# A change to a kernel

A Trainium2 kernel in raw Bass. Each change is traced through the code before it is run; then its result is given, and at the end why.

## The inputs

From the reference program:

~~~python
D_MODEL = 2048
BATCH = 1
SEQ = 256
DEPTH = 2
N_A_LAYERS = DEPTH // 2
N_B_LAYERS = DEPTH - N_A_LAYERS
SSM_EXPAND = 2
D_INNER = SSM_EXPAND * D_MODEL
SSM_HEADDIM = 64
N_SSM_HEADS = D_INNER // SSM_HEADDIM
N_SSM_GROUPS = 8
HEADS_PER_GROUP = N_SSM_HEADS // N_SSM_GROUPS
D_STATE = 128
CONV_W = 4
SSD_CHUNK = 128
GN = N_SSM_GROUPS * D_STATE
CONV_DIM = D_INNER + 2 * GN
D_IN_PROJ = D_INNER + CONV_DIM + N_SSM_HEADS
HEAD_DIM = 64
N_Q_HEADS = D_MODEL // HEAD_DIM
N_KV_HEADS = 8
Q_PER_KV = N_Q_HEADS // N_KV_HEADS
WINDOW = 128
KV_WIDTH = N_KV_HEADS * HEAD_DIM
ROPE_THETA = 10000.0
ATTN_SCALE = 1.0 / math.sqrt(HEAD_DIM)
D_FF = 4 * D_MODEL
DEEPNORM_ALPHA = (2.0 * DEPTH) ** 0.25
DEEPNORM_BETA = (8.0 * DEPTH) ** -0.25
LN_EPS = 1e-5
RMS_EPS = 1e-5
kernel_name = 'yoco_ssd_swa_sink_hybrid'
_drawn_inputs = setup_inputs
def setup_inputs(seed: int = 0) -> dict:
    key = jax.random.key(seed)
    ks = jax.random.split(key, 20)
    f32 = jnp.float32
    nrm = lambda k, shape, scale: jax.random.normal(k, shape, f32) * scale
    x = jax.random.normal(ks[0], (BATCH, SEQ, D_MODEL), f32)
    a_w_in = nrm(ks[1], (N_A_LAYERS, D_MODEL, D_IN_PROJ), D_MODEL ** -0.5)
    a_conv_w = nrm(ks[2], (N_A_LAYERS, CONV_W, CONV_DIM), CONV_W ** -0.5)
    a_conv_b = nrm(ks[3], (N_A_LAYERS, CONV_DIM), 0.02)
    dt0 = jnp.exp(jax.random.uniform(ks[4], (N_A_LAYERS, N_SSM_HEADS), f32,
                                     math.log(1e-3), math.log(1e-1)))
    a_dt_bias = dt0 + jnp.log(-jnp.expm1(-dt0))
    a_A_log = jnp.log(jax.random.uniform(ks[5], (N_A_LAYERS, N_SSM_HEADS), f32, 1.0, 16.0))
    a_D = 1.0 + nrm(ks[6], (N_A_LAYERS, N_SSM_HEADS), 0.1)
    a_norm_w = 1.0 + nrm(ks[7], (N_A_LAYERS, D_INNER), 0.02)
    a_w_out = nrm(ks[8], (N_A_LAYERS, D_INNER, D_MODEL), DEEPNORM_BETA * D_INNER ** -0.5)
    kv_w = jnp.concatenate([
        nrm(ks[9], (D_MODEL, KV_WIDTH), D_MODEL ** -0.5),
        nrm(ks[10], (D_MODEL, KV_WIDTH), DEEPNORM_BETA * D_MODEL ** -0.5)], axis=1)
    b_w_q = nrm(ks[11], (N_B_LAYERS, D_MODEL, N_Q_HEADS * HEAD_DIM), D_MODEL ** -0.5)
    b_sinks = nrm(ks[12], (N_B_LAYERS, N_Q_HEADS), 0.5)
    b_w_o = nrm(ks[13], (N_B_LAYERS, N_Q_HEADS * HEAD_DIM, D_MODEL),
                DEEPNORM_BETA * (N_Q_HEADS * HEAD_DIM) ** -0.5)
    mlp_w1 = nrm(ks[14], (DEPTH, D_MODEL, D_FF), DEEPNORM_BETA * D_MODEL ** -0.5)
    mlp_w2 = nrm(ks[15], (DEPTH, D_FF, D_MODEL), DEEPNORM_BETA * D_FF ** -0.5)
    ln_g = 1.0 + nrm(ks[16], (DEPTH, 2, D_MODEL), 0.02)
    ln_b = nrm(ks[17], (DEPTH, 2, D_MODEL), 0.02)
    return {'x': x, 'a_w_in': a_w_in, 'a_conv_w': a_conv_w, 'a_conv_b': a_conv_b,
            'a_dt_bias': a_dt_bias, 'a_A_log': a_A_log, 'a_D': a_D, 'a_norm_w': a_norm_w,
            'a_w_out': a_w_out, 'kv_w': kv_w, 'b_w_q': b_w_q, 'b_sinks': b_sinks,
            'b_w_o': b_w_o, 'mlp_w1': mlp_w1, 'mlp_w2': mlp_w2, 'ln_g': ln_g, 'ln_b': ln_b}
def setup_inputs(seed=0):
    import zlib
    import numpy as np
    out = dict(_drawn_inputs(seed))
    spreads = {}
    factors = {'a_conv_b': 6.149, 'a_norm_w': 23.728, 'b_sinks': 29.712}
    for name, (base, spread) in spreads.items():
        noise = np.random.default_rng([zlib.crc32(name.encode()), seed]).standard_normal(out[name].shape)
        drawn = base * np.exp(spread * noise) if base else spread * noise
        out[name] = __import__('jax').numpy.asarray(drawn.astype(out[name].dtype))
    for name, factor in factors.items():
        out[name] = (out[name] * factor).astype(out[name].dtype)
    return out
~~~

## The kernel

This version passes the check below. Parts that the changes do not touch are left out, as marked.

~~~python
from collections import defaultdict
from contextlib import contextmanager
import numpy as np
import concourse.bass as bass
from concourse import mybir
F32 = mybir.dt.float32
F32R = mybir.dt.float32r
ACT = mybir.ActivationFunctionType
ALU = mybir.AluOpType
AX = mybir.AxisListType
P = 128
T = 256
NH = T // P
D = 2048
KT = D // P
DI = 4096
NG = 8
GH = 8
HD = 64
GW = GH * HD
DS = 128
NHD = NG * GH
# ... lines 23 to 26 left out
BLK = 512
# ... lines 28 to 31 left out
COL_Z, COL_XS, COL_B, COL_C, COL_DT = 0, DI, 2 * DI, 2 * DI + NG * DS, 2 * DI + 2 * NG * DS
CH = 1024
RAW = 4
RING = 8
# ... lines 36 to 38 left out
V_CONV, V_NORM, V_LNG, V_LNB, V_SINK, V_HEAD, V_END = 0, 240, 272, 336, 400, 432, 624
# ... lines 40 to 47 left out
OUTPUT_PIECES = [(h, slice(c, c + BLK)) for h in range(NH) for c in range(0, D, BLK)]
# ... lines 49 to 53 left out
    def step(self, sem):
        return 16 if sem in self.by_dma else 1
    def up(self, sem):
        self.n[sem] += 1
        return self.step(sem)
    def now(self, sem, back=0):
        return (self.base[sem] + (self.n[sem] - back)) * self.step(sem)
    def next(self, sem, k=1):
        self.n[sem] += k
        return self.now(sem)
# ... lines 64 to 77 left out
            self.base[sem] = 0
            self.n[sem] = start[sem] + k * times
def build(nc, t, out):
    w_hi_done = nc.alloc_semaphore("w_hi_done")
# ... lines 82 to 88 stand in the diff
    o_split = nc.alloc_semaphore("o_split")
    cross_out = nc.alloc_semaphore("cross_out")
# ... lines 91 to 96 stand in the diff
    dt_ready = nc.alloc_semaphore("dt_ready")
    cs_ready = nc.alloc_semaphore("cs_ready")
    cs_turned = nc.alloc_semaphore("cs_turned")
    decayed = nc.alloc_semaphore("decayed")
# ... lines 101 to 134 left out
    vectors_in = nc.alloc_semaphore("vectors_in")
# ... lines 136 to 142 left out
    cs_rows = nc.dram_tensor("cs_rows", (NHD, T), F32).ap()
    by_dma = {keys_doubled, rows_out, rows_in, *loaded, *x_in, ident_in, consts_in, vectors_in, x_again_in, gains_in, out_done}
# ... lines 145 to 151 left out
    raw = place("raw", [P, RAW, CH])
    whi = place("whi", [P, RING, CH], F32R)
    wlo = place("wlo", [P, RING, CH], F32R)
    actA = place("actA", [P, KT, 2, T], F32R)
# ... lines 156 to 163 left out
    cs = place("cs", [P, NH, NHD])
# ... lines 165 to 171 left out
    dtb, alg, Dsk = [vec[:, V_HEAD + i * NHD:V_HEAD + (i + 1) * NHD] for i in range(3)]
    cwg = place("cwg", [P, 2, 30])
    dt = place("dt", [P, NH, NHD])
    te = place("te", [P, NHD])
    ecs = place("ecs", [P, NHD])
# ... lines 177 to 207 left out
    eA = put("eA", [P, NHD])
    dv = put("dv", [P, 12, NH * NHD])
# ... lines 210 to 231 left out
    ps = nc.alloc_psum_tensor("ps", [P, 8, BLK], F32)
# ... lines 233 to 240 left out
    def group_chunks(g, first=False):
        cols = [COL_B + g * DS, COL_C + g * DS] + [COL_XS + g * GW + i * P for i in range(4)]
        if first:
            for q in range(4):
                yield t["w_in"], q * BLK, cols[2], 2 * P
            cols = [COL_DT - NHD] + cols[4:] + cols[:2]
# ... lines 247 to 251 left out
    def slab_chunks(w, row):
        for nb in range(4):
            for r in range(8):
                yield w, row + r * 2 * P, nb * BLK, BLK
    def mlp_chunks(layer, s, first=False):
        if first:
            for r in range(8):
                yield t["w1"][layer], r * 2 * P, s * D, BLK
        for i in range(4 if first else 0, 16):
            for r in range(2):
                yield t["w1"][layer], r * CH, s * D + i * P, P
        yield from slab_chunks(t["w2"][layer], s * D)
    block = nc.Block()
    with block:
        @block.sync
        def _(e):
            C = Counts(e, by_dma)
            n = [0]
            def load(w, r, c, cols, also_next=False, wait=True):
                if wait and C.any(w_split, back=-1 if also_next else 0):
                    e.wait_ge(w_split, C.now(w_split, back=-1 if also_next else 0))
                C.n[w_split] += 1
                s = n[0] % RAW
                e.dma_start(
                    raw[:, s, :].rearrange("p (k n) -> p k n", n=cols), column_chunk(w, r, c, cols)).then_inc(
# ... lines 277 to 284 left out
            def load_first_group():
                load_x(0)
                for k, args in enumerate(group_chunks(0, first=True)):
# ... lines 288 to 290 left out
                    if k == 3:
                        e.dma_start(vec[:, :], t["vectors"]).then_inc(vectors_in, C.up(vectors_in))
# ... lines 293 to 296 left out
            C.n[w_split] = 1 - RAW
# ... lines 298 to 313 left out
            for w, blocks in ((t["kv_w"], 2), (t["w_q"], 2)):
                for nb in range(blocks):
                    for r in range(8):
                        load(w, r * 2 * P, nb * BLK, BLK)
            rest = [("o", nb, c) for nb, c in OUT_AFTER_UNITS] + [("o", nb, c) for nb in (2, 3) for c in range(8)]
            for kind, nb, r in FILLS[2:] + rest:
                load(t["w_q"] if kind == "q" else t["w_o"], r * 2 * P, nb * BLK, BLK)
            mlp(1)
            for h, cols in OUTPUT_PIECES:
                e.wait_ge(output_ready, C.next(output_ready))
                e.dma_start(out[0, h * P:(h + 1) * P, cols], res[:, h, cols]).then_inc(out_done, C.up(out_done))
            e.wait_ge(out_done, C.now(out_done))
        @block.tensor
        def _(e):
# ... lines 328 to 334 left out
            def chunk():
                s = C.n[w_split] % RING
                e.wait_ge(w_split, C.next(w_split))
                return s
            def first_two_row_tiles(act):
                fill(0)
                fill(1)
# ... lines 342 to 357 stand in the diff
                                            act[:, 4 * q + k, 0, :], start=False, stop=(q == k == 3))
                    last.then_inc(w_used, C.up(w_used))
            def row_tile(b, act, ready={}, inside={}, lo_last=True):
# ... lines 361 to 364 left out
                for h in range(2):
                    s = chunk()
                    for k in range(8):
# ... lines 368 to 372 left out
                        e.matmul(ps[:, b, :], whi[:, s, k * P:(k + 1) * P],
                                 act[:, kt, :, :].rearrange("p a n -> p (a n)"), start=(kt == 0), stop=False)
                    slots.append(s)
                    for half in (range(2) if lo_last and h else () if lo_last else (h,)):
                        for k in range(8):
                            kt = 8 * half + k
                            last = e.matmul(ps[:, b, T:2 * T], wlo[:, slots[half], k * P:(k + 1) * P], act[:, kt, 0, :],
                                            start=False, stop=(kt == KT - 1))
                        last.then_inc(w_used, C.up(w_used))
            def column_chunk_products(b0, act, c, ready=0, inside={}, second_half=None):
                if ready:
                    e.wait_ge(act_split, C.next(act_split, ready))
                s = chunk()
                order = [(k, h) for h in range(NH) for k in range(2)] if second_half else [
                    (k, h) for k in range(2) for h in range(NH)]
                for i, (k, h) in enumerate(order):
# ... lines 389 to 393 left out
                    w = slice(k * BLK, (k + 1) * BLK)
                    tk = slice(h * P, (h + 1) * P)
                    e.matmul(ps[:, b0 + h, :], act[:, kt, 0, tk], whi[:, s, w], start=(kt == 0), stop=False)
                    e.matmul(ps[:, b0 + h, :], act[:, kt, 0, tk], wlo[:, s, w], start=False, stop=False)
                    last = e.matmul(ps[:, b0 + h, :], act[:, kt, 1, tk], whi[:, s, w], start=False, stop=(kt == KT - 1))
                last.then_inc(w_used, C.up(w_used))
            def column_block(b0, act, ready=None, after=None):
                if (ready or {}).get(0, 0) == 4:
                    e.wait_ge(act_split, C.next(act_split, 4))
                    ready = {4: 4}
                fill(b0)
                fill(b0 + 1)
                for c in range(8):
                    column_chunk_products(b0, act, c, (ready or {}).get(c, 0))
                    for f in (after or {}).get(c, ()):
                        f()
            def column_block_by_halves(b0, act, ready=((), ()), after=((), ())):
                slots = []
                for h in range(NH):
                    fill(b0 + h)
                    tk = slice(h * P, (h + 1) * P)
                    for c in range(8):
                        if c in ready[h]:
                            e.wait_ge(act_split, C.next(act_split, ready[h][c]))
                        if h == 0:
                            slots.append(chunk())
                        for k in range(2):
                            kt = 2 * c + k
                            w = slice(k * BLK, (k + 1) * BLK)
                            hi_w, lo_w = whi[:, slots[c], w], wlo[:, slots[c], w]
# ... lines 424 to 430 left out
                        if c in after[h]:
                            after[h][c]()
            def slab(act, ready=None, after=None, by_halves=None):
                for nb in range(3 if by_halves else 4):
                    column_block(2 * (nb % 2), act, ready if nb == 0 else None, after if nb == 0 else None)
                if by_halves:
                    column_block_by_halves(2, act, after=((), by_halves))
# ... lines 438 to 440 left out
                    last = e.transpose(ps[:, b, i * P:(i + 1) * P], x, ident[:, :])
                last.then_inc(full[b], C.up(full[b]))
            def zero_products(n):
# ... lines 444 to 450 stand in the diff
                transposes(5, [dth[:, 1, c * P:(c + 1) * P] for c in range(NH)])
            def dt_sums():
                e.wait_ge(dt_ready, C.next(dt_ready))
                e.wait_ge(consts_in, C.next(consts_in))
                fill(4)
                for c in range(NH):
                    last = e.matmul(ps[:, 4, c * NHD:(c + 1) * NHD], kst[:, K_TRI:K_TRI + P],
                                    dv[:, 11, c * NHD:(c + 1) * NHD], start=True, stop=True)
                last.then_inc(full[4], C.up(full[4]))
                fill(5)
                e.matmul(ps[:, 5, 0:NHD], kst[:, K_STRI:K_STRI + P], dv[:, 11, 0:NHD],
                                       start=True, stop=True).then_inc(full[5], C.up(full[5]))
            def cs_transposes():
                e.wait_ge(cs_ready, C.next(cs_ready))
                fill(6)
                for c in range(NH):
                    last = e.transpose(ps[0:NHD, 6, c * P:(c + 1) * P], cs[:, c, :], ident[:, :])
# ... lines 468 to 497 left out
            def first_group():
                first_two_row_tiles(actA)
                C.n[xT_ready] += 6
# ... lines 501 to 507 stand in the diff
                    row_tile(i % 2, actA)
                    if i in pieces:
                        pieces[i]()
                    if i == 0:
                        C.n[xT_ready] += 6
                column_block(2, actA, after={5: [s67]})
# ... lines 514 to 526 left out
            slab(actA, ready={0: 1, 2: 1, 4: 1, 6: 1},
                 after={3: [s4], 5: [lambda: intra(1, 7)], 7: [s67]})
            slab(act1, ready={0: 1, 2: 1, 4: 1, 6: 1}, by_halves=during(0))
            def column_block_at_norm(after=()):
                pieces = {0: 1, 2: 1, 4: 1, 6: 1}
                turned = {3 + g: (lambda g=g: norm_transposes(1, g)) for g in range(4)}
                column_block_by_halves(0, actA, ready=(pieces, pieces), after=(turned, after))
# ... lines 534 to 536 left out
            def mlp_slab(by_halves=None):
                for i in range(16):
                    row_tile(4 + i % 2, actA)
                slab(actB, ready={c: 2 for c in range(8)}, by_halves=by_halves)
            def first_mlp_slab():
                column_block_at_norm(after={7: lambda: f_transposes(0)})
                for i in range(4, 16):
                    row_tile(4 + i % 2, actA)
# ... lines 545 to 562 left out
            def scores(b, c, j):
# ... lines 564 to 567 left out
                for i in range(4):
                    rows, bank, k = slice((i % 2) * HD, (i % 2 + 1) * HD), 4 + i % 2, (i // 2) * w
# ... lines 570 to 573 left out
            def p_transposes(c):
# ... lines 575 to 579 left out
                for k in range(4 * (1 + c)):
                    head, at = (k // 2, k % 2 * P) if c else (k, 0)
                    for a in range(2):
                        tk = slice(a * HD, (a + 1) * HD)
# ... lines 584 to 597 left out
            def project(nb, c):
# ... lines 599 to 602 left out
                column_chunk_products(b0, actA, c)
# ... lines 604 to 610 left out
            def attention():
                fills = iter(FILLS)
                def filler(inside={}):
                    kind, nb, c = next(fills)
                    if kind == "q":
# ... lines 616 to 619 left out
                        column_chunk_products(b0, actA, c, inside=inside)
# ... lines 621 to 633 left out
            column_block(2, actA, after={3: [lambda: k_transposes(0)], 4: [lambda: k_transposes(1)]})
            column_block(0, actA)
# ... lines 636 to 648 left out
            column_block(0, actB)
            column_block_by_halves(2, actB, after=((), during(0)))
            mlp({7: lambda: None})
        @block.scalar
        def _(e):
            C = Counts(e, by_dma)
            C.n[w_used] = -1
            def split_weights():
                i = C.n[w_hi_done]
                if i < TOTAL:
                    s, r = i % RING, i % RAW
                    e.wait_ge(loaded[r], C.next(loaded[r]))
                    e.activation(whi[:, s, :], raw[:, r, :], ACT.Copy).then_inc(w_hi_done, C.up(w_hi_done))
            def step():
                C.n[w_used] += 1
                if C.n[w_hi_done] < TOTAL and C.any(w_used, back=RING - 1 - LEAD):
                    e.wait_ge(w_used, C.now(w_used, back=RING - 1 - LEAD))
                split_weights()
# ... lines 667 to 672 left out
            def x_hi(g):
                e.wait_ge(x_in[g], C.next(x_in[g]))
                hi(actA[:, 4 * g:4 * g + 4, 0, :], xin[:, 4 * g:4 * g + 4, :])
            def split_first_chunk():
                e.wait_ge(loaded[0], C.next(loaded[0]))
                e.activation(whi[:, 0, 0:BLK], raw[:, 0, 0:BLK], ACT.Copy).then_inc(first_hi_done, C.up(first_hi_done))
                e.activation(whi[:, 0, BLK:CH], raw[:, 0, BLK:CH], ACT.Copy).then_inc(w_hi_done, C.up(w_hi_done))
            x_hi(0)
            split_first_chunk()
            for g in range(1, 4):
                x_hi(g)
                split_weights()
            def constants_out():
# ... lines 686 to 693 stand in the diff
            def dt_exp():
                C.n[full[5]] += 1
                e.wait_ge(nab_ready, C.next(nab_ready))
# ... lines 697 to 702 stand in the diff
            def dt_cs2():
                e.wait_ge(full[6], C.next(full[6]))
                e.activation(cst[0:NHD, :], ps[0:NHD, 6, 0:T], ACT.Copy).then_inc(free[6], C.up(free[6]))
# ... lines 706 to 729 left out
            def decay(c, par):
# ... lines 731 to 738 left out
                e.activation(em[:, c, :], em[:, c, :], ACT.Exp, scale=-1.0).then_inc(decayed, C.up(decayed))
# ... lines 740 to 751 left out
            def first_group():
                split_weights()
                split_weights()
# ... lines 755 to 760 left out
                step()
                tanh(3)
                step()
# ... lines 764 to 769 stand in the diff
                cross(5, 10)
                step()
                tanh(5)
                step()
                cross(0, 12)
                step()
                tanh(0)
                step()
# ... lines 778 to 795 stand in the diff
            def group(par, last=False):
                step()
                z_tanh()
# ... lines 799 to 864 left out
            for _ in range(2 * SLAB_CHUNKS - 9 - 6):
# ... lines 866 to 878 left out
            def normed_hi(h, g, buf):
                hi(actA[:, 4 * g:4 * g + 4, 0, h * P:(h + 1) * P],
# ... lines 881 to 957 left out
            def exps(c):
                e.wait_ge(maxima_ready, C.next(maxima_ready))
                w = T if c else P
                for i in (0, 2, 1, 3):
# ... lines 962 to 964 left out
                    ins = e.activation(pb[:, i, 0:w], ps[:, b, k:k + w], ACT.Exp, bias=nm[:, i:i + 1], scale=SCALE,
# ... lines 966 to 968 left out
                e.activation(es[:, :], sb_[:, :], ACT.Exp).then_inc(exps_ready, C.up(exps_ready))
# ... lines 970 to 1026 left out
        def _(e):
            C = Counts(e, by_dma)
            C.n[w_used] = -1
            def split_weights():
                i = C.n[w_split]
                if i < TOTAL:
                    s, r = i % RING, i % RAW
                    e.wait_ge(w_hi_done, C.next(w_hi_done))
                    e.tensor_tensor(wlo[:, s, :], raw[:, r, :], whi[:, s, :].bitcast(F32), ALU.subtract).then_inc(
                        w_split, C.up(w_split))
            def step():
                C.n[w_used] += 1
                split_weights()
            def products():
                e.wait_ge(w_used, C.now(w_used))
            def lo(dst, src, hi_part, done=act_split):
                e.wait_ge(act_hi_done, C.next(act_hi_done))
                e.tensor_tensor(dst, src, hi_part.bitcast(F32), ALU.subtract).then_inc(done, C.up(done))
# ... lines 1045 to 1047 left out
                return x.rearrange("p (h d) -> p h d", h=n)
            def per_head(x, g):
                return x[:, bass.ds(g * GH, GH)].unsqueeze(2).broadcast_to([P, GH, HD])
            def x_lo(g):
# ... lines 1052 to 1064 stand in the diff
            def vectors_out():
                e.wait_ge(vectors_in, C.next(vectors_in))
                e.tensor_scalar(cw, cw, 0.5, None, ALU.mult).then_inc(dve_step, C.up(dve_step))
                e.wait_ge(dve_step, C.now(dve_step))
            def rotations_out():
                e.wait_ge(consts_in, C.next(consts_in))
                e.tensor_copy(cosb[:, :, :].rearrange("p c n -> p (c n)"), kst[:, K_COS:K_COS + 64])
                e.tensor_copy(sinb[:, :, :].rearrange("p c n -> p (c n)"), kst[:, K_SIN:K_SIN + 64])
            def dt_add():
                e.wait_ge(cross_out, C.next(cross_out))
# ... lines 1075 to 1082 stand in the diff
                                dtb[:, :].unsqueeze(1).broadcast_to([P, NH, NHD]), ALU.add).then_inc(
                                    free[5], C.up(free[5]))
# ... lines 1085 to 1113 stand in the diff
                    free[4], C.up(free[4]))
                e.wait_ge(free[4], C.now(free[4]))
                e.memset(small[:, 95:96], 0.0).then_inc(cs_ready, C.up(cs_ready))
                C.n[free[5]] += 1
# ... lines 1118 to 1120 left out
            def conv_sum(i):
                x = i % 2
                e.wait_ge(cross_out, C.next(cross_out))
                e.tensor_tensor(xpad[:, x, 3:3 + T], ps[:, x, 0:T], xpad[:, x, 3:3 + T], ALU.add).then_inc(
                    free[x], C.up(free[x]))
            def conv(i, par, summed=False):
# ... lines 1127 to 1131 left out
                e.tensor_scalar(xh[:, x, :], xpad[:, x, 3:3 + T], w[3], w[4], ALU.mult, ALU.add).then_inc(
                    dve_step, C.up(dve_step))
                e.wait_ge(dve_step, C.now(dve_step))
                for k in (2, 1):
                    e.scalar_tensor_tensor(xh[:, x, :], xpad[:, x, k:k + T], w[k], xh[:, x, :], ALU.mult, ALU.add).then_inc(
                        dve_step, C.up(dve_step))
                    e.wait_ge(dve_step, C.now(dve_step))
                e.scalar_tensor_tensor(xh[:, x, :], xpad[:, x, 0:T], w[0], xh[:, x, :], ALU.mult, ALU.add).then_inc(
                    conv_done, C.up(conv_done))
            def silu(i, par):
                e.wait_ge(tanh_done, C.next(tanh_done))
                e.scalar_tensor_tensor(xT[:, par, i, :], thb[:, i % 2, :], 1.0, xh[:, i % 2, :],
                                                  ALU.add, ALU.mult).then_inc(xT_ready, C.up(xT_ready))
            def z_out():
                for c in range(NH):
                    e.wait_ge(z_tanh_done, C.next(z_tanh_done))
                    e.scalar_tensor_tensor(zs[:, c, :], yb[:, c, :], 1.0, ps[:, 2 + c, :],
                                                                ALU.add, ALU.mult).then_inc(
                                                                    free[2 + c], C.up(free[2 + c]))
            def d1(c, g):
                e.wait_ge(full[4 + c], C.next(full[4 + c]))
                e.tensor_tensor(heads(xdt[:, c, :]), heads(ps[:, 4 + c, :]), per_head(dt[:, c, :], g),
                                                 ALU.mult).then_inc(dve_step, C.up(dve_step))
                e.tensor_tensor(heads(xD[:, c, :]), heads(ps[:, 4 + c, :]), per_head(Dsk, g),
                                                     ALU.mult).then_inc(free[4 + c], C.up(free[4 + c]))
                if c:
                    e.wait_ge(dve_step, C.now(dve_step))
                    e.tensor_tensor(heads(xde[:, :]), heads(xdt[:, 0, :]), per_head(te, g), ALU.mult).then_inc(
                        xdt_ready, C.up(xdt_ready))
            def bc_out():
                e.wait_ge(full[6], C.next(full[6]))
                for c in range(NH):
                    e.tensor_tensor(bcb[:, 2 * c, :], ps[:, 6, 2 * c * P:(2 * c + 1) * P], tri[:, :], ALU.mult)
                e.tensor_copy(bcb[:, 1, :], ps[:, 6, P:2 * P]).then_inc(free[6], C.up(free[6]))
            def d23(c):
                e.wait_ge(decayed, C.next(decayed))
                x = em[:, c, :].rearrange("p (h n) -> p h n", h=GH)
                e.tensor_tensor(x, x, bcb[:, 2 * c, :].unsqueeze(1).broadcast_to([P, GH, P]), ALU.mult).then_inc(
                    m_ready, C.up(m_ready))
            def gate(c):
                e.scalar_tensor_tensor(yb[:, c, :], yb[:, c, :], 0.5, zs[:, c, :], ALU.mult, ALU.mult).then_inc(
                    y_ready, C.up(y_ready))
            def d4():
                e.wait_ge(full[5], C.next(full[5]))
                e.tensor_tensor(yb[:, 0, :], ps[:, 5, :], xD[:, 0, :], ALU.add).then_inc(free[5], C.up(free[5]))
                e.wait_ge(free[5], C.now(free[5]))
                gate(0)
            def d5(g):
                e.wait_ge(full[4], C.next(full[4]))
                e.tensor_tensor(heads(xde[:, :]), heads(ps[:, 4, :]), per_head(ecs, g), ALU.mult).then_inc(
                    free[4], C.up(free[4]))
                e.wait_ge(free[4], C.now(free[4]))
                e.tensor_tensor(xde[:, :], xde[:, :], xD[:, 1, :], ALU.add).then_inc(dve_step, C.up(dve_step))
                e.wait_ge(dve_step, C.now(dve_step))
                e.wait_ge(full[7], C.next(full[7]))
                e.tensor_tensor(yb[:, 1, :], ps[:, 7, :], xde[:, :], ALU.add).then_inc(free[7], C.up(free[7]))
                e.wait_ge(free[7], C.now(free[7]))
                gate(1)
            def d8(c, g):
                e.wait_ge(full[4 + c], C.next(full[4 + c]))
                e.tensor_tensor(
                    yT[:, bass.ds(4 * g, 4), c * P:(c + 1) * P], tiles(4 + c),
                    nw[:, bass.ds(4 * g, 4)].unsqueeze(2).broadcast_to([P, 4, P]), ALU.mult).then_inc(
                        free[4 + c], C.up(free[4 + c]))
            def first_group():
                vectors_out()
                split_weights()
                e.tensor_copy(cwg[:, 0, :], cw[:, 0:30]).then_inc(dve_step, C.up(dve_step))
                e.wait_ge(dve_step, C.now(dve_step))
                split_weights()
                conv_sum(2)
                conv_sum(3)
                conv(2, 0, summed=True)
                step()
# ... lines 1206 to 1217 stand in the diff
                conv(5, 0)
                step()
                step()
                silu(5, 0)
                conv(0, 0)
                step()
                step()
                silu(0, 0)
# ... lines 1226 to 1236 stand in the diff
                    step()
            def lo_y(half, g):
                act = act1 if half else actA
# ... lines 1240 to 1295 left out
            def add_block(nb, stats=False, first=False):
                products()
                for h in range(NH):
                    add(nb, h, first)
# ... lines 1300 to 1302 left out
            def add(nb, h, first=False):
                b = 2 * (nb % 2) + h
                r = res[:, h, nb * BLK:(nb + 1) * BLK]
                if first:
                    ins = e.scalar_tensor_tensor(r, r, ALPHA, ps[:, b, :], ALU.mult, ALU.add)
                else:
                    ins = e.tensor_tensor(r, ps[:, b, :], r, ALU.add)
                ins.then_inc(free[b], C.up(free[b]))
            def block_stats(nb, h):
                b = 2 * (nb % 2) + h
                e.wait_ge(free[b], C.now(free[b]))
                e.bn_stats(bst[:, h, nb * 6:(nb + 1) * 6], res[:, h, nb * BLK:(nb + 1) * BLK]).then_inc(
# ... lines 1315 to 1374 left out
            def centre(h):
                e.wait_ge(rstd_ready, C.next(rstd_ready))
                for g in range(4):
                    r = res[:, h, g * BLK:(g + 1) * BLK]
                    e.tensor_scalar(r, r, mvb[:, h, 0:1], rstd[:, h:h + 1], ALU.subtract, ALU.mult).then_inc(
# ... lines 1380 to 1404 left out
            def residual(k):
                h, nb, part = k // 8, k // 2 % 4, k % 2
                cols = slice(nb * BLK, (nb + 1) * BLK)
# ... lines 1408 to 1411 left out
                if part == 0:
                    e.scalar_tensor_tensor(r, r, ALPHA, gb[:, 0, cols], ALU.mult, ALU.mult).then_inc(
# ... lines 1414 to 1421 left out
            def last_norm():
                slab_end = C.now(w_used, back=-7)
                e.wait_ge(gains_in, C.next(gains_in, 2))
                for h in range(NH):
                    half_statistics(h, slab_end)
                    pieces = [cols for hh, cols in OUTPUT_PIECES if hh == h]
                    for cols in pieces:
                        e.scalar_tensor_tensor(res[:, h, cols], res[:, h, cols], mvb[:, h, 0:1], gb[:, 0, cols],
                                               ALU.subtract, ALU.mult).then_inc(centred, C.up(centred))
                    e.wait_ge(rstd_ready, C.next(rstd_ready))
                    e.wait_ge(centred, C.now(centred))
                    for cols in pieces:
                        e.scalar_tensor_tensor(res[:, h, cols], res[:, h, cols], rstd[:, h:h + 1], gb[:, 1, cols],
                                               ALU.mult, ALU.add).then_inc(output_ready, C.up(output_ready))
            def relu2(i):
                b = 4 + i % 2
                e.wait_ge(cross_out, C.next(cross_out))
                e.tensor_tensor(fb[:, i % 2, :], ps[:, b, 0:T], mcross[:, i % 2, :], ALU.add).then_inc(
                    free[b], C.up(free[b]))
                e.wait_ge(free[b], C.now(free[b]))
                e.scalar_tensor_tensor(fsq[:, i % 2, :], fb[:, i % 2, :], 0.0, fb[:, i % 2, :],
                                                   ALU.max, ALU.mult).then_inc(f_squared, C.up(f_squared))
            def f_lo(i):
                lo(actB[:, i, 1, :], fsq[:, i % 2, :], actB[:, i, 0, :])
            def ftok_relu2(h):
# ... lines 1447 to 1452 left out
                e.tensor_tensor(ftok[:, h, :], ftok[:, h, :], ftok[:, h, :], ALU.mult).then_inc(
# ... lines 1454 to 1497 left out
            def rope(b0, halves=range(NH)):
                for h in halves:
# ... lines 1500 to 1507 left out
                    e.tensor_tensor(xb[:, :, 1, :], x[:, :, 0, :], s, ALU.mult).then_inc(free[b0 + h], C.up(free[b0 + h]))
# ... lines 1509 to 1532 left out
            def maxima(b, c, j):
# ... lines 1534 to 1538 left out
                e.tensor_tensor(src, src, mask.unsqueeze(1).unsqueeze(1).broadcast_to([P, 2, 2, w]), ALU.add).then_inc(
# ... lines 1540 to 1545 left out
                e.scalar_tensor_tensor(mm_, mx, SCALE, sk, ALU.mult, ALU.max).then_inc(dve_step, C.up(dve_step))
                e.wait_ge(dve_step, C.now(dve_step))
                e.tensor_tensor(sb_, sk, mm_, ALU.subtract)
                e.tensor_scalar(nm, mm_, -1.0, None, ALU.mult).then_inc(maxima_ready, C.up(maxima_ready))
            def sums():
                e.wait_ge(exps_ready, C.next(exps_ready))
                e.tensor_tensor(den, rs, es, ALU.add).then_inc(dve_step, C.up(dve_step))
                e.wait_ge(dve_step, C.now(dve_step))
                e.reciprocal(rinv, den).then_inc(sums_ready, C.up(sums_ready))
# ... lines 1555 to 1636 left out
        def _(e):
            C = Counts(e, by_dma)
            def rows(g):
# ... lines 1640 to 1642 left out
                e.dma_start(csb[:, :, :].rearrange("p h n -> p (h n)"),
                            cs_rows[g * GH:(g + 1) * GH, :].rearrange("(a h) n -> a (h n)", a=1).broadcast_to([P, GH * T])
                            ).then_inc(rows_in, C.up(rows_in))
            def group_rstd():
                e.tensor_tensor(var, ss, per_gw, ALU.mult).then_inc(pool_step, C.up(pool_step))
                e.wait_ge(pool_step, C.now(pool_step))
                e.tensor_tensor(var, var, epsilon, ALU.add).then_inc(pool_step, C.up(pool_step))
                e.wait_ge(pool_step, C.now(pool_step))
                e.tensor_tensor(rstd, var, mhalf, ALU.pow).then_inc(rstd_ready, C.up(rstd_ready))
            def norm_rstd():
                for h in range(NH):
                    e.wait_ge(mean_var_ready, C.next(mean_var_ready))
                    e.tensor_tensor(var[:, h:h + 1], mvb[:, h, 1:2], epsilon[:, h:h + 1], ALU.add).then_inc(
                        pool_step, C.up(pool_step))
# ... lines 1657 to 1662 stand in the diff
            e.dma_start(cs_rows[:, :], cst[0:NHD, :]).then_inc(rows_out, C.up(rows_out))
            e.wait_ge(rows_out, C.now(rows_out))
            rows(0)
            for g in range(NG):
                if g + 1 < NG:
# ... lines 1668 to 1673 stand in the diff
            def gains(l):
                for i, src in enumerate((t["ln_g"], t["ln_b"])):
                    e.dma_start(gb[:, i, :], src[l // 2, l % 2:l % 2 + 1, :].broadcast_to([P, D])).then_inc(
                        gains_in, C.up(gains_in))
# ... lines 1678 to 1684 left out
            for a in range(2):
                own, other = slice(a * HD, (a + 1) * HD), slice((1 - a) * HD, (2 - a) * HD)
# ... lines 1687 to 1747 left out
~~~

## The check

Each version is built for the chip and then run in the instruction-level simulator with its race detector on. The run must end, and the outputs must be finite and agree with the reference within bounds. A version can fail by a data race, a semaphore race, a deadlock, NaN or inf, wrong values, a read of memory that it has not written, or a refusal by the build. The simulator fills memory that was never written with NaN and refuses most reads of bytes that still belong to an earlier tile. The race detector takes semaphore waits and drains, with what follows from them, as order. Queue order serves between TensorE's matmuls and transposes, except in the row-tile case below; on another engine it does not order a compute instruction's write after an earlier compute instruction's read, whatever the distance. It also counts as data races, when nothing orders them, two engines on one PSUM bank and 32-partition quadrant, reads included; two matmuls from different row tiles of one tiling mode into one bank and quadrant; and two Pool instructions in which different Q7 cores both read or both write the same 16 partitions, the cores being counted from each operand's start partition. A wait on an engine's compute instruction covers its earlier compute instructions. Most reads of SBUF or PSUM bytes last written under another tensor's name are refused, padding included.

## Change 1, to the kernel above

~~~diff
--- before.py
+++ after.py
@@ -82,7 +82,6 @@
     w_split = nc.alloc_semaphore("w_split")
     w_used = nc.alloc_semaphore("w_used")
     first_hi_done = nc.alloc_semaphore("first_hi_done")
-    first_split = nc.alloc_semaphore("first_split")
     zeros_ready = nc.alloc_semaphore("zeros_ready")
     act_hi_done = nc.alloc_semaphore("act_hi_done")
     act_split = nc.alloc_semaphore("act_split")
@@ -91,6 +90,7 @@
     dve_step = nc.alloc_semaphore("dve_step")
     pool_step = nc.alloc_semaphore("pool_step")
     group_sums = nc.alloc_semaphore("group_sums")
+    rec_ready = nc.alloc_semaphore("rec_ready")
     clamped = nc.alloc_semaphore("clamped")
     nab_ready = nc.alloc_semaphore("nab_ready")
     uexp_ready = nc.alloc_semaphore("uexp_ready")
@@ -342,16 +342,16 @@
                 for q in range(4):
                     e.wait_ge(act_split, C.next(act_split))
                     if q == 0:
-                        s = 0
-                        e.wait_ge(first_split, C.next(first_split))
+                        e.wait_ge(first_hi_done, C.next(first_hi_done))
                     else:
-                        s = chunk()
+                        e.wait_ge(w_hi_done, C.next(w_hi_done))
                     for k in range(4):
                         if q == 0 and k == 2:
-                            s = chunk()
+                            e.wait_ge(w_hi_done, C.next(w_hi_done))
                         for b in range(2):
-                            e.matmul(ps[:, b, :], whi[:, s, (2 * k + b) * P:(2 * k + b + 1) * P],
+                            e.matmul(ps[:, b, :], whi[:, q, (2 * k + b) * P:(2 * k + b + 1) * P],
                                      act[:, 4 * q + k, :, :].rearrange("p a n -> p (a n)"), start=(q == k == 0), stop=False)
+                    s = chunk()
                     for k in range(4):
                         for b in range(2):
                             last = e.matmul(ps[:, b, T:2 * T], wlo[:, s, (2 * k + b) * P:(2 * k + b + 1) * P],
@@ -444,7 +444,7 @@
                 for _ in range(n):
                     e.matmul(ps[:, 1, 0:P], st[:, 0:P], st[:, 0:P], start=True, stop=True)
             e.wait_ge(zeros_ready, C.next(zeros_ready))
-            zero_products(20)
+            zero_products(17)
             def dt_transposes():
                 e.wait_ge(dt_summed, C.next(dt_summed))
                 e.wait_ge(ident_in, C.next(ident_in))
@@ -501,7 +501,9 @@
                 row_tile(4, actA, lo_last=False)
                 for i in range(4):
                     row_tile(i % 2, actA, lo_last=i > 0)
-                column_block(2, actA, after={0: [dt_transposes], 4: [dt_sums], 6: [cs_transposes]})
+                    if i == 0:
+                        dt_transposes()
+                column_block(2, actA, after={3: [dt_sums], 4: [cs_transposes]})
             def group(par, prev):
                 pieces = {0: lambda: s1(prev), 3: s4_both}
                 for i in range(6):
@@ -686,8 +688,6 @@
                 e.wait_ge(consts_in, C.next(consts_in))
                 e.activation(tri[:, :], kst[:, K_TRI:K_TRI + P], ACT.Copy)
                 e.activation(amask[:, :, :].rearrange("p a n -> p (a n)"), kst[:, K_AMASK:K_AMASK + 2 * P], ACT.Copy)
-                e.wait_ge(vectors_in, C.next(vectors_in))
-                e.activation(eA[:, :], alg[:, :], ACT.Exp)
             def dt_cross(used):
                 e.wait_ge(w_used, used)
                 e.activation(dth[:, 0, :], ps[:, 4, T:2 * T], ACT.Copy).then_inc(cross_out, C.up(cross_out))
@@ -697,6 +697,8 @@
                 e.activation(dv[:, 2, :], dv[:, 1, :], ACT.Exp).then_inc(uexp_ready, C.up(uexp_ready))
             def dt_decays():
                 e.wait_ge(cs_ready, C.next(cs_ready))
+                e.wait_ge(vectors_in, C.next(vectors_in))
+                e.activation(eA[:, :], alg[:, :], ACT.Exp)
                 e.activation(ecs[:, :], cs[:, 1, :], ACT.Exp)
                 e.wait_ge(full[5], C.next(full[5]))
                 e.activation(te[:, :], ps[:, 5, 0:NHD], ACT.Exp).then_inc(free[5], C.up(free[5]))
@@ -764,6 +766,7 @@
                 step()
                 cross(4, 8)
                 step()
+                dt_exp()
                 tanh(4)
                 step()
                 constants_out()
@@ -778,18 +781,14 @@
                 cross(1, 14)
                 step()
                 tanh(1)
-                step()
-                step()
-                dt_exp()
                 for _ in range(4):
                     step()
                 C.n[full[4]] += 1
                 dt_decays()
                 step()
-                step()
-                step()
                 dt_cs2()
-                step()
+                for _ in range(5):
+                    step()
             def hi_y(half, g):
                 act = act1 if half else actA
                 hi(act[:, 4 * g:4 * g + 4, 0, :], yT[:, 16 * half + 4 * g:16 * half + 4 * g + 4, :])
@@ -1052,13 +1051,9 @@
                 lo(actA[:, 4 * g:4 * g + 4, 1, :], xin[:, 4 * g:4 * g + 4, :], actA[:, 4 * g:4 * g + 4, 0, :])
             e.memset(st[:, 0:P], 0.0).then_inc(zeros_ready, C.up(zeros_ready))
             e.memset(xpad[:, :, 0:3], 0.0)
-            def split_first_chunk():
-                for cols, hi_done, split in ((slice(0, BLK), first_hi_done, first_split), (slice(BLK, CH), w_hi_done, w_split)):
-                    e.wait_ge(hi_done, C.next(hi_done))
-                    e.tensor_tensor(wlo[:, 0, cols], raw[:, 0, cols], whi[:, 0, cols].bitcast(F32), ALU.subtract).then_inc(
-                        split, C.up(split))
             x_lo(0)
-            split_first_chunk()
+            e.wait_ge(first_hi_done, C.next(first_hi_done))
+            split_weights()
             for g in range(1, 4):
                 x_lo(g)
                 split_weights()
@@ -1075,8 +1070,8 @@
                 e.tensor_tensor(dth[:, 1, :], ps[:, 4, 0:T], dth[:, 0, :], ALU.add).then_inc(free[4], C.up(free[4]))
                 e.wait_ge(free[4], C.now(free[4]))
                 e.memset(small[:, 95:96], 0.0).then_inc(dt_summed, C.up(dt_summed))
-            v, nab, u, den_, rec, s_, s2_, q_, lp = [dv[:, i, :] for i in range(9)]
-            def softplus():
+            v, nab, u, den_, rec = [dv[:, i, :] for i in range(5)]
+            def dt_in():
                 e.wait_ge(full[5], C.next(full[5]))
                 e.tensor_tensor(v.rearrange("p (c h) -> p c h", c=NH),
                                 ps[:, 5, 0:2 * P].rearrange("p (c n) -> p c n", c=NH)[:, :, NHD:2 * NHD],
@@ -1085,29 +1080,10 @@
                 e.wait_ge(free[5], C.now(free[5]))
                 e.scalar_tensor_tensor(nab, v, -1.0, v, ALU.mult, ALU.min).then_inc(nab_ready, C.up(nab_ready))
                 e.wait_ge(uexp_ready, C.next(uexp_ready))
+            def dt_reciprocal():
                 e.tensor_scalar(den_, u, 2.0, None, ALU.add).then_inc(dve_step, C.up(dve_step))
                 e.wait_ge(dve_step, C.now(dve_step))
-                e.reciprocal(rec, den_).then_inc(dve_step, C.up(dve_step))
-                e.wait_ge(dve_step, C.now(dve_step))
-                e.tensor_tensor(s_, u, rec, ALU.mult).then_inc(dve_step, C.up(dve_step))
-                e.wait_ge(dve_step, C.now(dve_step))
-                e.tensor_tensor(s2_, s_, s_, ALU.mult).then_inc(dve_step, C.up(dve_step))
-                e.wait_ge(dve_step, C.now(dve_step))
-                e.tensor_scalar(q_, s2_, 1.0 / 15, None, ALU.mult).then_inc(dve_step, C.up(dve_step))
-                e.wait_ge(dve_step, C.now(dve_step))
-                for k in (13, 11, 9, 7, 5, 3):
-                    e.scalar_tensor_tensor(q_, q_, 1.0 / k, s2_, ALU.add, ALU.mult).then_inc(dve_step, C.up(dve_step))
-                    e.wait_ge(dve_step, C.now(dve_step))
-                e.scalar_tensor_tensor(lp, q_, 1.0, s_, ALU.add, ALU.mult).then_inc(dve_step, C.up(dve_step))
-                e.wait_ge(dve_step, C.now(dve_step))
-                e.tensor_scalar(lp, lp, 2.0, None, ALU.mult).then_inc(dve_step, C.up(dve_step))
-                e.wait_ge(dve_step, C.now(dve_step))
-                dtf = dt[:, :, :].rearrange("p c h -> p (c h)")
-                e.scalar_tensor_tensor(dtf, v, 0.0, lp, ALU.max, ALU.add).then_inc(dve_step, C.up(dve_step))
-                e.wait_ge(dve_step, C.now(dve_step))
-                e.scalar_tensor_tensor(
-                    dv[:, 11, :].rearrange("p (c h) -> p c h", c=NH), dt[:, :, :], -1.0,
-                    eA[:, :].unsqueeze(1).broadcast_to([P, NH, NHD]), ALU.mult, ALU.mult).then_inc(dt_ready, C.up(dt_ready))
+                e.reciprocal(rec, den_).then_inc(rec_ready, C.up(rec_ready))
             def dt_sums():
                 e.wait_ge(full[4], C.next(full[4]))
                 e.tensor_copy(cs[:, :, :].rearrange("p c h -> p (c h)"), ps[:, 4, 0:2 * NHD]).then_inc(
@@ -1206,12 +1182,14 @@
                 conv(3, 0, summed=True)
                 silu(2, 0)
                 step()
-                step()
                 dt_add()
+                step()
                 silu(3, 0)
                 step()
                 step()
+                dt_in()
                 conv(4, 0)
+                dt_reciprocal()
                 step()
                 step()
                 silu(4, 0)
@@ -1226,11 +1204,8 @@
                 conv(1, 0)
                 step()
                 silu(1, 0)
-                step()
-                step()
-                softplus()
-                step()
-                step()
+                for _ in range(4):
+                    step()
                 dt_sums()
                 rotations_out()
                 for _ in range(6):
@@ -1657,6 +1632,32 @@
                     e.wait_ge(pool_step, C.now(pool_step))
                     e.tensor_tensor(rstd[:, h:h + 1], var[:, h:h + 1], mhalf[:, h:h + 1], ALU.pow).then_inc(
                         rstd_ready, C.up(rstd_ready))
+            v, _, u, _, rec, s_, s2_, q_, lp = [dv[:, i, :] for i in range(9)]
+            def softplus():
+                e.wait_ge(rec_ready, C.next(rec_ready))
+                e.tensor_tensor(s_, u, rec, ALU.mult).then_inc(pool_step, C.up(pool_step))
+                e.wait_ge(pool_step, C.now(pool_step))
+                e.tensor_tensor(s2_, s_, s_, ALU.mult).then_inc(pool_step, C.up(pool_step))
+                e.wait_ge(pool_step, C.now(pool_step))
+                e.tensor_scalar(q_, s2_, 1.0 / 15, None, ALU.mult).then_inc(pool_step, C.up(pool_step))
+                e.wait_ge(pool_step, C.now(pool_step))
+                for k in (13, 11, 9, 7, 5, 3):
+                    e.tensor_scalar(q_, q_, 1.0 / k, None, ALU.add).then_inc(pool_step, C.up(pool_step))
+                    e.wait_ge(pool_step, C.now(pool_step))
+                    e.tensor_tensor(q_, q_, s2_, ALU.mult).then_inc(pool_step, C.up(pool_step))
+                    e.wait_ge(pool_step, C.now(pool_step))
+                e.tensor_scalar(v, v, 0.0, None, ALU.max)
+                e.tensor_scalar(q_, q_, 1.0, 2.0, ALU.add, ALU.mult).then_inc(pool_step, C.up(pool_step))
+                e.wait_ge(pool_step, C.now(pool_step))
+                e.tensor_tensor(lp, q_, s_, ALU.mult).then_inc(pool_step, C.up(pool_step))
+                e.wait_ge(pool_step, C.now(pool_step))
+                dtf = dt[:, :, :].rearrange("p c h -> p (c h)")
+                e.tensor_tensor(dtf, v, lp, ALU.add).then_inc(pool_step, C.up(pool_step))
+                e.wait_ge(pool_step, C.now(pool_step))
+                e.tensor_scalar(q_, dtf, -1.0, None, ALU.mult).then_inc(pool_step, C.up(pool_step))
+                e.wait_ge(pool_step, C.now(pool_step))
+                e.tensor_tensor(dv[:, 11, :].rearrange("p (c h) -> p c h", c=NH), q_.rearrange("p (c h) -> p c h", c=NH),
+                                eA[:, :].unsqueeze(1).broadcast_to([P, NH, NHD]), ALU.mult).then_inc(dt_ready, C.up(dt_ready))
             for x, value in ((mhalf, -0.5), (per_gw, 1.0 / GW), (epsilon, EPS)):
                 e.memset(x, value)
             e.wait_ge(cs_turned, C.next(cs_turned))
@@ -1668,6 +1669,7 @@
                     rows(g + 1)
                 e.wait_ge(y_squared, C.next(y_squared, 2))
                 group_rstd()
+            softplus()
             e.wait_ge(yT_done, C.next(yT_done))
             for h in range(NH):
                 e.dma_start(res[:, h, :], t["x"][0, h * P:(h + 1) * P, :]).then_inc(x_again_in, C.up(x_again_in))
~~~

### Trace

1. Hunks in order.
 - Semaphores: `first_split` is removed and `rec_ready` added.
 - PE `first_two_row_tiles`: hi products wait on `first_hi_done`/`w_hi_done` and index `whi[:, q, ...]`; `chunk()` moves ahead of the lo products. Banks 0 and 1.
 - `zero_products(20)` becomes 17. Bank 1.
 - PE `first_group`: `dt_transposes` moves after row tile 0 (bank 5); `dt_sums` moves to chunk 3 (banks 4, 5); `cs_transposes` moves to chunk 4 (bank 6).
 - ScalarE: the `eA` exponential moves from `constants_out` to `dt_decays`, after `cs_ready`; `dt_exp` moves before `tanh(4)`; steps are regrouped.
 - VectorE: `split_first_chunk` is replaced by one wait and `split_weights`; `softplus` is cut to `dt_in` plus `dt_reciprocal`; `dt_add` moves up one step.
 - Pool: a new `softplus`, and its call after the `for g in range(NG)` loop. It touches `dv`, `dt`, `eA`, `pool_step`, `dt_ready`.

2. First tiles. Is the removed `first_split` still needed? At q=0 PE waits `first_hi_done` ≥ 1 and reads columns 0 to 511 of `whi` slot 0 (k=0,1 give (2k+b)·128 up to 511). At k=2 it waits `w_hi_done` ≥ 1, whose increment sits on the copy of `slice(BLK, CH)`. At q=1, 2, 3 it waits 2, 3, 4, and slots 1, 2, 3 are what ScalarE's `i % RING` writes for i=1, 2, 3. The lo products follow `chunk()`, which gives s = 0, 1, 2, 3 and waits `w_split` ≥ 1..4. These agree with q.

3. VectorE for the same chunks: it waits `first_hi_done` ≥ 1, then `split_weights` waits `w_hi_done` ≥ 1 and writes all of `wlo` slot 0 with one `w_split` increment. `raw` slot 0 was already covered, since ScalarE's copies waited `loaded[0]`. Each semaphore keeps one incrementing engine. The removed half-chunk increment on `first_split` had no reader besides PE, and that wait is gone too. Three fewer zero products alter only bank 1, which the start flag later overwrites.

4. Bank 5 handoff. PE transposes into bank 5 after row tile 0, having waited `dt_summed`; VectorE's `dt_add` posts that after the bank 4 read and the `free[4]` wait. `dt_in` waits `full[5]`, frees bank 5, posts `nab_ready`, then waits `uexp_ready`; ScalarE's `dt_exp` waits `nab_ready` and posts it. Step counts around these calls depend partly on left-out lines such as 755 to 760, so the full interleaving of this part cannot be formed.

5. Pool operands. `tensor_scalar`, `tensor_tensor` and the broadcast of `eA` are all on SBUF, so no PSUM is reached. `rec_ready` is on the reciprocal, after VectorE's own waits. Columns `v`, `u`, `rec` come from VectorE and ScalarE before that point: `u` through `uexp_ready`, `v` through `free[5]`. The in-place `max` on `v` comes after VectorE's read in `nab`, which `nab_ready` and the chain to `rec_ready` cover. The `max` has no increment itself; the wait on the later `q_` instruction covers earlier ones on the engine. Within the function the order holds.

6. Who posts `dt_ready` now? The VectorE increment was in the deleted half of `softplus`. The printed new one is Pool's last `tensor_tensor` of `softplus`. PE's `dt_sums` begins `e.wait_ge(dt_ready, C.next(dt_ready))`, so PE needs value 1 from Pool at chunk 3 of `column_block(2, actA, ...)` in `first_group`.

7. Where is Pool when that is wanted? Its stream: the memsets of `mhalf`, `per_gw`, `epsilon`; `e.wait_ge(cs_turned, ...)`; the store of `cst` to `cs_rows`; the wait on `rows_out`; `rows(0)`; then eight trips, each waiting `y_squared` by 2 more (2, 4, ... 16) and running `group_rstd()`. Only after trip g=7 comes `softplus()`, at the loop's own indentation level, followed by the `yT_done` wait.

8. Can `cs_turned` or `y_squared` be met without `dt_ready`? The increment of `cs_turned` is on a line left out. The `cst` it announces is written in `dt_cs2`, which waits `full[6]`, posted by PE's `cs_transposes` at chunk 4, after `dt_sums` at chunk 3. Should that unseen increment come earlier, g=0 still waits `y_squared` ≥ 2, the squares of group 0's gated outputs.

9. Those outputs need VectorE `d4` and `d5`, which come after `dt_sums()` in VectorE's `first_group`. That `dt_sums` waits `full[4]`, posted by PE's `dt_sums` after `dt_ready`. ScalarE's `dt_decays` waits `cs_ready`, posted only at the end of VectorE's `dt_sums`. So the ring closes: Pool waits on `cs_turned`, or failing that on `y_squared`; both hang on PE passing `dt_ready`; `dt_ready` is posted by Pool further down the same queue. The Trainium skill states that GpSimd's queue is strict FIFO, so `softplus` cannot overtake the waits. Nothing in the loop depends on data or schedule, so the ring holds on every run.

10. The moved `eA`. ScalarE now writes it in `dt_decays` after `cs_ready`; Pool's `softplus` reads it to make `dv[:, 11, :]`, which feeds `dt_sums`, which yields `cs_ready`. Had `softplus` stood early enough, it would read `eA` unwritten. That would be a second fault once the call is moved ahead of step 8's wait; here Pool stops at that wait and never reaches the reading instruction.

11. Remaining: `dt_cs2` comes sooner after `dt_decays`, with `full[6]` waited. The ScalarE steps from `tanh(1)` on were 2 + 4 + 1 + 2 + 1 = 10 and are now 4 + 1 + 5 = 10. VectorE's after `silu(1, 0)` up to `dt_sums()` go from 4 to 4. Both balance.

12. Weighing: one fault now, and one that an earlier `softplus` would meet. The Pool ordering cycle is certain and comes first; the early read of `eA` would arise only with `softplus` placed earlier. No race shows in the printed lines before the stall. The forecast is that PE stops at `dt_ready` in the first group, VectorE at `full[4]`, ScalarE at `cs_ready`, Pool at `cs_turned`, and the run cannot end.

Verdict before the run: it deadlocks (chance of passing: 2 in 100).

### Result

The version deadlocked.

~~~text
DeadlockException: Deadlock detected!
simulate(): machine quiescent with 17 timeline(s) still parked — deadlock:
  core 0 I-14200: parked on SemWait { wait: SyncWait { sync_type: semaphore, id: 117, ant_name: Some("cs_ready"), wait_mode: sem_ge_imm, wait_value: Some(1), wait_reg: None }, receive_overhead_ns: 4 }
  core 0 I-163: parked on SemWait { wait: SyncWait { sync_type: semaphore, id: 101, ant_name: Some("w_split"), wait_mode: sem_ge_imm, wait_value: Some(23), wait_reg: None }, receive_overhead_ns: 0 }
  core 0 I-18083: parked on SemWait { wait: SyncWait { sync_type: semaphore, id: 153, ant_name: Some("full4"), wait_mode: sem_ge_imm, wait_value: Some(1), wait_reg: None }, receive_overhead_ns: 7 }
  core 0 I-2184: parked on SemWait { wait: SyncWait { sync_type: semaphore, id: 116, ant_name: Some("dt_ready"), wait_mode: sem_ge_imm, wait_value: Some(1), wait_reg: None }, receive_overhead_ns: 12 }
[cut]
~~~

## Trying a fix

Step 9 found the ring: `dt_ready` 1, `full4` 1 and `cs_ready` 1 are its links, and Pool's line is cut. `softplus()` must precede Pool's wait on `cs_turned`. Step 10's `eA` must move too: written before `uexp_ready`, it reaches Pool through `rec_ready`.

~~~diff
--- before.py
+++ after.py
@@ -695,9 +695,9 @@
                 C.n[full[5]] += 1
                 e.wait_ge(nab_ready, C.next(nab_ready))
+                e.wait_ge(vectors_in, C.next(vectors_in))
+                e.activation(eA[:, :], alg[:, :], ACT.Exp)
                 e.activation(dv[:, 2, :], dv[:, 1, :], ACT.Exp).then_inc(uexp_ready, C.up(uexp_ready))
             def dt_decays():
                 e.wait_ge(cs_ready, C.next(cs_ready))
-                e.wait_ge(vectors_in, C.next(vectors_in))
-                e.activation(eA[:, :], alg[:, :], ACT.Exp)
                 e.activation(ecs[:, :], cs[:, 1, :], ACT.Exp)
                 e.wait_ge(full[5], C.next(full[5]))
@@ -1661,4 +1661,5 @@
             for x, value in ((mhalf, -0.5), (per_gw, 1.0 / GW), (epsilon, EPS)):
                 e.memset(x, value)
+            softplus()
             e.wait_ge(cs_turned, C.next(cs_turned))
             e.dma_start(cs_rows[:, :], cst[0:NHD, :]).then_inc(rows_out, C.up(rows_out))
@@ -1670,5 +1671,4 @@
                 e.wait_ge(y_squared, C.next(y_squared, 2))
                 group_rstd()
-            softplus()
             e.wait_ge(yT_done, C.next(yT_done))
             for h in range(NH):
~~~

Pool now waits only on `rec_ready` before it posts `dt_ready`. The increment of `uexp_ready` follows the write of `eA`, and VectorE waits on it before `rec_ready`, so `eA` is ordered for Pool. `Counts` carries `pool_step` onwards unchanged. What remains open is what the stall hid: the ScalarE steps around `dt_cs2` against `w_used`, and the bytes that `put` gives `eA` and `dv`. Both rest on left-out lines, so a pass is likely, not certain. Chance of passing: 85 in 100.

The patched version passed the check.

The pass confirms that the ring is gone and that the steps around `dt_cs2` end; the patched version was not run on a chip. The patch cures the fault and keeps `softplus` on Pool. The hunk that moves `eA` was not tested alone. It gives up `eA`'s place after `cs_ready` and puts it inside the `nab_ready` to `uexp_ready` handoff. The forecast's "waits only on `rec_ready`" omits Pool's own `pool_step` waits.

## Why change 1 failed

The deciding rule is from the Trainium skill: GpSimd's queue is strict FIFO, so a later instruction of that queue cannot satisfy an earlier wait in it. Before the change VectorE ran `softplus()` ahead of its own `dt_sums()`, and `eA` was written in `constants_out()`, which stood ahead of `dt_exp()`, so `uexp_ready` covered it.

A chip would hang too, by the same waits (not run).

The trace in hindsight. Steps 6 to 9 decided it, and they hold. The message bears out step 12 for PE, VectorE and ScalarE; that Pool stood at `cs_turned` stays likely.

Steps 8 and 9 rested partly on left-out lines, such as the increments of `cs_turned` and `y_squared`, and the calls of `d4` and `d5`. Step 4 left the interleaving around `dt_in` open; VectorE's wait on `full4` in the failing run shows that it got through, and the patched version ran to its end.

Step 10's early read of `eA` was not met in the failing run, since `softplus` stood behind Pool's wait on `cs_turned`. The patched version moves the write along with the call, so neither run tests that fault alone.

To carry over. When a computation moves to another engine, find every wait that stands ahead of its call on that engine and check that none depends, directly or through another engine, on an increment that the moved code makes. Then check that each operand it reads is written before the semaphore that admits it.
